# A change to a kernel

A Trainium2 kernel in Tile. Each change is traced through the code before it is run; then its result is given, and at the end why.

## The inputs

From the reference program:

~~~python
D_MODEL = 1024
BATCH = 1
SEQ = 256
DEPTH = 2
HEAD_DIM = 64
N_HEADS_A = 8
N_HEADS_B = 8
N_HEADS_C = 8
N_HEADS_D = 8
MOBA_BLOCK = 256
MOBA_TOPK = 3
MOBA_Q_CHUNK = 32
DILATED_BRANCHES = ((128, 1), (512, 4), (2048, 16))
Q_BLOCK = 128
MLA_Q_RANK = 256
MLA_KV_RANK = 256
MLA_NOPE_DIM = 64
MLA_ROPE_DIM = 32
MLA_V_DIM = 64
ROPE_THETA = 10000.0
REL_BUCKETS = 32
REL_MAX_DIST = 2048
D_FF = 2816
CONV_WIDTH = 3
NORM_EPS = 1e-6
N_EVEN = (DEPTH + 1) // 2
N_ODD = DEPTH // 2
AB_IN = 3 * HEAD_DIM * (N_HEADS_A + N_HEADS_B)
AB_OUT = HEAD_DIM * (N_HEADS_A + N_HEADS_B)
CD_IN = MLA_Q_RANK + MLA_KV_RANK + MLA_ROPE_DIM + 3 * HEAD_DIM * N_HEADS_D
CD_OUT = MLA_V_DIM * N_HEADS_C + HEAD_DIM * N_HEADS_D
N_META = 16
EPS = 1e-6
A_HEADS = 4
A_HEAD_DIM = 64
A_WIDTH = A_HEADS * A_HEAD_DIM
A_DECAY_RANK = 64
A_ICLR_RANK = 64
A_GATE_RANK = 128
A_GN_EPS = 64e-5
A_DECAY_SCALE = 0.6065306597126334
A_TOTAL = 3 * A_WIDTH + 2 * A_DECAY_RANK + 2 * A_ICLR_RANK + A_GATE_RANK
def setup_inputs(seed=0):
    out = dict(first_inputs(seed))
    for name, value in second_inputs(seed + 1).items():
        if name != "x":
            out[name + "_2"] = value
    return out
def setup_inputs(seed=0):
    import zlib
    import numpy as np
    out = dict(_drawn_inputs(seed))
    spreads = {}
    factors = {'mla_q_norm_g': 8.0,
     'ffn_conv_b': 2.738,
     'rw_gn_g_2': 5.429,
     'rw_gn_b_2': 5.88,
     'gl_norm_g_2': 5.336,
     'norm2_g_2': 3.317,
     'final_g_2': 2.76}
    for name, (base, spread) in spreads.items():
        noise = np.random.default_rng([zlib.crc32(name.encode()), seed]).standard_normal(out[name].shape)
        drawn = base * np.exp(spread * noise) if base else spread * noise
        out[name] = jnp.asarray(drawn.astype(out[name].dtype))
    for name, factor in factors.items():
        out[name] = (out[name] * factor).astype(out[name].dtype)
    return out
~~~

## The kernel

This version passes the check below. Parts that the changes do not touch are left out, as marked.

~~~python
import numpy as np
L, S, D, KD = 272, 256, 1024, 8
FF, FFE, NE, CAP = 2816, 1408, 16, 34
def _c(a):
    return np.ascontiguousarray(a)
def _cols(v):
    return np.asarray(v).reshape(-1, 128).T
def _slab(w):
    k, n = w.shape
    return w.reshape(k // 128, 128, n).transpose(1, 0, 2)
def _chunks(w, groups):
    return np.concatenate([_slab(w[:, g]).reshape(128, -1) for g in groups], axis=1)
# ... lines 13 to 36 left out
def constants():
# ... lines 38 to 44 left out
        ("iota", np.tile(np.arange(1, CAP + 1), (128, 1))),
# ... lines 46 to 61 left out
    oh = np.zeros((32, 384), f32)
    ok = (d >= 0) & (d < S)
    oh[_t5_bucket(np.maximum(d, 0)), np.arange(384)] = ok
    base_a = np.where(ok, 0.0, -1e30)
    mult = (d <= 128).astype(int) + ((d % 4 == 0) & (d <= 512)) + ((d % 16 == 0) & (d <= 2048))
# ... lines 67 to 85 left out
    lv = {}
    for dd in range(2):
        f = (lambda a, b: a < b) if dd == 0 else (lambda a, b: a > b)
        g = (lambda a, b: a <= b) if dd == 0 else (lambda a, b: a >= b)
        parts = [g(pq, q64), f(pq, q64)]
# ... lines 91 to 104 left out
    items.append(("gs", np.tile(np.concatenate([t % 64 != 0, t % 64 != 63]), (128, 1))))
# ... lines 106 to 111 left out
def prep(I):
# ... lines 113 to 162 left out
    for l in range(2):
        for j in range(11):
            c = slice(256 * j, 256 * j + 256)
# ... lines 166 to 169 left out
    wo = np.asarray(I["w_out_2"]).reshape(2, 8, 128, D)
    units = []
    for ks in OUT_PASS:
        w = wo[:, ks].transpose(0, 2, 1, 3)
        n = 1024 // len(ks)
        units += [w[..., c:c + n].reshape(2, 128, 1024) for c in range(0, D, n)]
    A["w_out2"] = _c(np.stack(units, 1))
    eg = [_r(0, 512), _r(512, 1024), _r(1024, 1408)]
    for n in ("1", "3"):
        e = np.asarray(I[f"e_w{n}_2"]).reshape(2, NE, 8, 128, FFE).transpose(0, 1, 3, 2, 4)
        o = np.empty((2, NE, 128, 8 * FFE), np.float32)
        off = 0
        for g in eg:
            m = 8 * len(g)
            o[..., off:off + m] = e[..., g].reshape(2, NE, 128, m)
            off += m
        A[f"ew{n}"] = o
    A["ew2"] = _c(np.asarray(I["e_w2_2"]).reshape(2, NE, 11, 128, D).transpose(0, 1, 3, 2, 4))
    return A
HID = 3
BIGL = 1
HALVES = 2
FZ = (8.0, 4.0, 6.0, 3.0, 3.0)
UPK = 1
# ... lines 194 to 202 left out
HRB = 3
DSQ = 3
# ... lines 205 to 216 left out
RW = 'tile'
# ... lines 218 to 243 left out
from collections import deque
from contextlib import ExitStack
import concourse.bass as bass
import concourse.tile as tile
from concourse import mybir
F32 = mybir.dt.float32
F32R = mybir.dt.float32r
I32 = mybir.dt.int32
AF = mybir.ActivationFunctionType
# ... lines 253 to 258 stand in the diff
    def add(self, gen):
        self.q.append(gen)
        return gen
    def later(self, gen):
        if gen in self.q:
            self.q.remove(gen)
        self.q.append(gen)
    def __call__(self, us):
# ... lines 267 to 284 left out
    def finish(self, gen=None):
        if gen is not None and gen in self.q:
            self.q.remove(gen)
            self.q.appendleft(gen)
        while self.q and (gen is None or gen in self.q):
            for _ in self.q[0]:
# ... lines 291 to 293 left out
class Kit:
    def __init__(self, ctx, tc, A, O):
# ... lines 296 to 299 left out
        self.fill = Fill()
        self.ps = ctx.enter_context(tc.tile_pool(reuse_waits=RW, name="ps", bufs=8, space=bass.MemoryType.PSUM))
        self.keep = ctx.enter_context(tc.tile_pool(reuse_waits=RW, name="keep", bufs=1))
        self.tiny = ctx.enter_context(tc.tile_pool(reuse_waits=RW, name="tiny", bufs=4))
        self.x = self.keep.tile([128, KD, L], F32, name="x")
        self.ca = self.keep.tile([128, CONST["cst_a"].shape[1]], F32, name="ca")
        self.nc.scalar.dma_start(out=self.ca, in_=A["cst_a"])
        self.ident = self.cst("ident")
        self.ones = self.cst("ones")
    def widen(self, ctx, name, n, side="left", ring=None, size=4096, parts=1):
        ring = self.extras if ring is None else ring
        for i in range(n):
            pool = ctx.enter_context(self.tc.tile_pool(reuse_waits=RW, name=f"{name}_{i}", bufs=parts, side=side))
            ring.append((pool, size // parts, parts))
            ctx.callback(lambda: ring.pop())
    def cst(self, name):
        o, n = CA[name]
        return self.ca[:, o:o + n]
    def bank(self, name="bank"):
        return self.ps.tile([128, 512], F32, name=name, tag="bank")
    def slot(self, slot, src, n):
        pool, size, parts = slot
        ts = []
        for i in range(parts):
            t = pool.tile([128, size], F32, name="w")
            m = n // parts
            self.last = self.nc.sync.dma_start(out=t[:, :m], in_=src[:, i * m:i * m + m])
            ts.append(t)
        return ts
    def load(self, src, n=4096):
        self.turn += 1
        return self.slot(self.extras[(self.turn - 1) % len(self.extras)], src, n)[0]
    def mm(self, out, lhsT, rhs, start=True, stop=True):
        self.nc.tensor.matmul(out, lhsT, rhs, start=start, stop=stop, skip_group_check=True)
# ... lines 334 to 337 left out
    def split(self, src, a, into=None):
        n = src.shape[1] * src.shape[2]
        hi, lo = into or [self.hl.tile([128, 1024], F32R, name=i) for i in ("whi", "wlo")]
        v = lambda t: t.rearrange("p (a b) -> p a b", a=a)
        self.nc.scalar.activation(v(hi[:, :n]), src, AF.Copy)
        self.splits += 1
        (self.nc.gpsimd if self.splits in self.pool_share else self.nc.vector).tensor_tensor(v(lo[:, :n]), src, v(hi[:, :n].bitcast(F32)),
                                                                   op=OP.subtract)
        return v(hi[:, :n]), v(lo[:, :n])
    def units(self, thunks, ahead=1):
        todo, ready = deque(thunks), deque()
        while todo or ready:
            while todo and len(ready) <= ahead:
                src = todo.popleft()()
                ready.append(self.split(src, src.shape[1]))
            yield ready.popleft()
    def cols(self, src, ms, nk=KD, width=512):
        box = []
        def one(m):
# ... lines 357 to 360 left out
    def rows(self, src):
        box = []
        def one(i):
# ... lines 364 to 367 left out
    def tr(self, out, in_, n=None):
        k = in_.shape[0]
        self.nc.tensor.transpose(out, in_, self.ident[:k, :k] if n is None else n)
    def tr_mm(self, out, in_, n):
        self.mm(out, in_, n)
    def rstd(self, ps_cols, n, scale, eps=EPS):
        nc = self.nc
        v = self.tiny.tile([128, 24], F32, name="rv")
        nc.vector.tensor_scalar(v[:, :n], ps_cols, scale, eps, op0=OP.mult, op1=OP.add)
        r = self.tiny.tile([128, 24], F32, name="rr")
        nc.gpsimd.tensor_tensor(r[:, :n], v[:, :n], self.cst("half")[:, :n], op=OP.pow)
        return r
    def add_squares(self, st, k, sq):
        j = 32 * (k % 4)
        self.mm(st[j:j + 32, :sq.shape[1]], self.ones[:, 0:32], sq, start=k < 4, stop=k >= 4)
    def token_sums(self, st, tiles, g4):
        self.nc.scalar.activation(g4, st[:, :g4.shape[1]], AF.Copy)
        out = self.bank()
        for t, t0 in enumerate(tiles):
            self.mm(out[:, t:t + 1], g4[:, t0:t0 + 128], self.ones[:, 0:1], start=t == 0)
        return out
def first_block(K, tap):
    tc, nc, A, fill = K.tc, K.nc, K.A, K.fill
    x = K.x
    T0 = 16
    two = lambda t: (t[0], t[1])
    with ExitStack() as cx:
        K.widen(cx, "wp", RING)
        K.hl = cx.enter_context(tc.tile_pool(reuse_waits=RW, name="hl1", bufs=HL1))
        P1 = cx.enter_context(tc.tile_pool(reuse_waits=RW, name="p1", bufs=1))
# ... lines 398 to 403 left out
        work = cx.enter_context(tc.tile_pool(reuse_waits=RW, name="wk1", bufs=1))
# ... lines 405 to 408 left out
        MIXW = [None]
# ... lines 410 to 457 left out
        def pair_sums(st, p, src, dve=False):
            sq = squares()
# ... lines 460 to 486 left out
        def post_norm(st, z, last=False):
            fill(100.0)
            with tc.high_priority(offset=HP1):
                bc = scale_of(st)
                st = K.bank()
                for p in range(4):
# ... lines 493 to 495 left out
                    if last:
                        for k in (2 * p, 2 * p + 1):
                            sq = squares().rearrange("p a b -> p (a b)")[:, :L]
# ... lines 499 to 546 left out
        def scores_soft(sc_ps, G, n, biases, scale):
# ... lines 548 to 556 left out
            pr = MIXW[0].tile([128, 512], F32, name="pr")
# ... lines 558 to 584 left out
        def attend(score, bias, scale, v, base, oT, m0, waits):
# ... lines 586 to 604 left out
            fill(waits)
            p1 = front(1)
            fill(waits)
            back(0, p0)
            p2 = front(2)
            fill(waits)
            back(1, p1)
            fill(waits)
            back(2, p2)
        def even_mixer(hT, oT, cy, bias):
            P = cy.enter_context(tc.tile_pool(reuse_waits=RW, name="even", bufs=1))
# ... lines 616 to 650 left out
        def odd_mixer(hT, oT, cy, c1v):
            P = cy.enter_context(tc.tile_pool(reuse_waits=RW, name="odd", bufs=1))
            WO = cy.enter_context(tc.tile_pool(reuse_waits=RW, name="oddw", bufs=1))
# ... lines 654 to 662 left out
            def strict(t, m, h, G):
                dg = t[:, m * h:m * h + m].rearrange("p (a q) -> p a q", a=G)
                nc.gpsimd.affine_select(dg, dg, pattern=[[0, G], [1, 128]], compare_op=OP.is_gt, fill=0.0,
                                        base=0, channel_multiplier=-1)
# ... lines 667 to 705 left out
            def mla_projs():
# ... lines 707 to 721 left out
                sq = []
# ... lines 723 to 737 left out
                g4 = squares()[:, 0]
# ... lines 739 to 762 left out
                cq = [t[:, 0:2] for t in cn]
                for g in range(2):
                    w = next(us)
                    for i in range(2):
                        ps = K.bank()
                        for m in range(2):
                            c0 = 256 * i + 128 * m
# ... lines 770 to 773 left out
                        gs = slice(4 * g + 2 * i, 4 * g + 2 * i + 2)
# ... lines 775 to 782 left out
                wk = []
                for c0 in (0, 64):
                    src = ukv(wbox[0])[:, :, :, c0:c0 + 64]
# ... lines 786 to 792 left out
                for i in range(2):
                    ps = K.bank()
                    for m in range(2):
                        c0 = 128 * (2 * i + m)
# ... lines 797 to 867 left out
        def conv_ffn(l, hT, gp, cy):
            P = cy.enter_context(tc.tile_pool(reuse_waits=RW, name="ffn", bufs=1))
# ... lines 870 to 900 left out
            gs = {}
            def up(c):
                ps = K.bank("up")
                ws = [next(us) for _ in range(2)] if c == 0 and UPK else None
# ... lines 905 to 956 left out
        def bias_table(BP, BG, BD):
# ... lines 958 to 965 left out
            gs = BG.tile([16, 384], F32, name="gs")
# ... lines 967 to 972 left out
            src = bass.AP(tensor=ap.tensor, offset=ap.offset, ap=[[1, 128], [384, 16], [1, 256]])
            return hk, src
        for l in range(2):
            with ExitStack() as cm:
                MP = cm.enter_context(tc.tile_pool(reuse_waits=RW, name="mixp", bufs=1))
                hT = [MP.tile([128, KD, S], F32R, name=f"hT{i}") for i in range(2)]
                oT = [MP.tile([128, KD, S], F32R, name=f"oT{i}") for i in range(2)]
                with ExitStack() as cy:
                    MIXW[0] = cy.enter_context(tc.tile_pool(reuse_waits=RW, name="mixw", bufs=4))
                    K.widen(cy, f"wm{l}", (EXM0, 0)[l])
                    if l == 0:
                        BP = cy.enter_context(tc.tile_pool(reuse_waits=RW, name="bpre", bufs=1))
                        BD = cy.enter_context(tc.tile_pool(reuse_waits=RW, name="bdr", bufs=1, space=bass.MemoryType.DRAM))
                        with tc.tile_pool(reuse_waits=RW, name="bg", bufs=1) as BG:
# ... lines 987 to 1000 left out
                    else:
                        C = cy.enter_context(tc.tile_pool(reuse_waits=RW, name="oddc", bufs=1))
# ... lines 1003 to 1014 left out
                src = A["ab_out" if l == 0 else "cd_out"]
                us = K.units(K.cols(src[0], range(4)) + K.cols(src[1], range(4)))
                fill.add(ADA[l, 2])
                nst = out_proj(us, oT, gp, cm.enter_context(tc.tile_pool(reuse_waits=RW, name="zp", bufs=1)))
            tap(f"xm{l}", x)
            with ExitStack() as cy:
                FP = cy.enter_context(tc.tile_pool(reuse_waits=RW, name="ffp", bufs=1))
# ... lines 1022 to 1031 left out
                if l == 0:
                    fill.add(ADA[1, 1])
            tap(f"xf{l}", x)
        fill.finish()
        K.hl = None
        return nst
def square_sums(K, sq, st, n, k):
    K.nc.scalar.activation(sq, K.x[:, k], AF.Square)
    K.add_squares(st, n, sq)
def second_block(K, tap, st=None):
    tc, nc, A, fill = K.tc, K.nc, K.A, K.fill
    x = K.x
    DEC = 0.6065306597126334
    with ExitStack() as c2x:
        P2 = c2x.enter_context(tc.tile_pool(reuse_waits=RW, name="p2", bufs=1))
        v2 = P2.tile([128, A["vec2"].shape[1]], F32, name="v2")
# ... lines 1048 to 1051 left out
        def derive(l, T):
# ... lines 1053 to 1064 left out
            ls = T.tile([128, 2, 64], F32, name="lsc")
            for i in range(2):
                nc.vector.tensor_tensor_reduce(ls[:, i], dl[:, 128 * i:128 * i + 64], dl[:, 128 * i + 64:128 * i + 128],
                                               scale=1.0, scalar=0.0, op0=OP.mult, op1=OP.add,
                                               accum_out=lam[:, i:i + 1])
            with ExitStack() as ci:
                if K.gelu is not None:
                    ci.enter_context(tc.issue_after(K.gelu.ins))
                nc.scalar.activation(lam[:, 0:2], lam[:, 0:2], AF.Exp)
            nc.vector.scalar_tensor_tensor(lam[:, 2:3], lam[:, 0:1], lam_init(l), lam[:, 1:2], op0=OP.add,
                                           op1=OP.subtract)
# ... lines 1076 to 1080 left out
        with tc.tile_pool(reuse_waits=RW, name="p2d", bufs=1) as T2:
            derived = [derive(l, T2) for l in range(2)]
        def token_scale(st, g4):
            r = K.rstd(K.token_sums(st, (0, 128, 144), g4)[:, 0:3], 3, 1.0 / (32 * D))
            return bcast_tok(lambda t, p: r[p, t:t + 1], 128)
        TT3 = ((0, slice(0, 128), 128, 0), (1, slice(0, 128), 128, 128), (2, slice(96, 128), 32, 240))
        def bcast_tok(col, width):
            b = K.bank()
            for t, r, n, c0 in TT3:
                K.tr(b[:, c0:c0 + n], col(t, r).to_broadcast([n, 128]), K.ident if t < 2 else K.ident[96:128, 96:128])
            return b[:, 0:L]
        def bcast_pair(pool, cols, w=None):
            w = pool.tile([128, 3, 2, 64], F32, name="bcw") if w is None else w
            nc.vector.tensor_copy(w, cols[:, :, :, None].to_broadcast([128, 3, 2, 64]))
            b = K.bank()
            for t, r, n, c0 in TT3:
                K.tr(b[:, c0:c0 + n], w[r, t].rearrange("p a b -> p (a b)"), K.ident if t < 2 else K.ident[96:128, 96:128])
            return b[:, 0:L]
        def proj(w, c0, n, uT, width):
            ps = K.bank()
            for k in range(KD):
                K.mm(ps[:n, :L], w[:, k * width + c0:k * width + c0 + n], uT[:, k], start=k == 0, stop=k == KD - 1)
            return ps
        def norm_split(nts, gcols, dst, st):
            bc = token_scale(st, nts[:, 0])
            for k in range(KD):
# ... lines 1107 to 1109 left out
                (nc.gpsimd if k % 3 == 1 else nc.vector).tensor_tensor(dst[1][:, k], t, dst[0][:, k].bitcast(F32),
                                                                        op=OP.subtract)
        def proj3(w, n, uT):
            ps = K.bank()
            for k in range(KD):
                K.mm3(ps[:n, :L], (w[0][:, k], w[1][:, k]), (uT[0][:, k], uT[1][:, k]), k == 0, k == KD - 1)
            return ps
        def unit3(w, n, uT):
            ps = K.bank()
            for k in range(KD):
                K.mm3(ps[:n, :L], (w[0][:, k], w[1][:, k]), (uT[0][:, k], uT[1][:, k]), k == 0, k == KD - 1)
                if k % UK == UK - 1:
                    yield 0.35 * UK
            return ps
        def mixer(l, mixT, swr, cm, ce, nst):
# ... lines 1125 to 1135 stand in the diff
            def unit_load(src):
                t = HR.tile([128, 1024], F32, name="w")
                nc.sync.dma_start(out=t[:, :src.shape[1]], in_=src)
                return t
            def cs(name, r=slice(0, 128)):
                o, n = C2[name]
                return c2[r, o:o + n]
            hw, hka, lam, sbl, sc_ = derived[l]
            tune = TUNE[l]
            P = cm.enter_context(tc.tile_pool(reuse_waits=RW, name="mxp", bufs=1))
# ... lines 1146 to 1151 left out
            cd = P.tile([128, CONST["cst_d"].shape[1]], F32, name="cd")
# ... lines 1153 to 1158 left out
            def group_stats(st, hp, sq):
                for t, t0 in enumerate((0, 128, 144)):
                    K.mm(st[:, 4 * t + 2 * hp:4 * t + 2 * hp + 2], sq[:, t0:t0 + 128], K.cst("hb"))
            def five(R):
                return [R.tile([128, 320], F32, name=f"s{i}") for i in range(5)]
            def project(R, box):
# ... lines 1165 to 1191 left out
                def others():
# ... lines 1193 to 1204 left out
                    def turned(h, raw):
                        pt = K.bank()
                        K.tr(pt[:, 0:128], raw[:, 0:128])
                        K.tr(pt[:, 128:256], raw[:, 128:256])
                        K.tr(pt[0:16, 256:384], raw[:, 256:272])
                        hs = slice(128 * h, 128 * h + 128)
                        nc.scalar.activation(dvt[:, :, hs], pt[:, 0:256].rearrange("p (a n) -> p a n", a=2), AF.Copy)
                        nc.vector.tensor_copy(dvl[:, hs], pt[0:16, 256:384])
                    for kind, i in list(tune["order"]) + [("end", 0)]:
                        while (kind, i) == tune["order"][-2] and len(wouts) < 8:
                            yield None
                        if kind != "end":
                            ps = yield from unit3(next(us), 32 if kind == "gad" else 128, uT)
                        after = None
                        if kind == "s":
# ... lines 1220 to 1223 left out
                            if i == 8:
                                nc.scalar.activation(gd, gd, AF.Tanh, scale=0.5)
                                nc.vector.tensor_scalar(gd, gd, 0.5, 0.5, op0=OP.mult, op1=OP.add)
                        elif kind == "gq":
                            nc.scalar.activation(gq[:, :L], ps[:, :L], AF.Copy, scale=32 ** -0.5)
# ... lines 1229 to 1263 left out
                def knorm(hp):
# ... lines 1265 to 1267 left out
                    sq = R.tile([128, L], F32, name="sqh")
# ... lines 1269 to 1353 left out
            def gla_decay(R, gq, gk, gad):
                f5 = five(R)
                la, ab = [f5[0], f5[2]], [f5[3], f5[4]]
# ... lines 1357 to 1392 left out
            HB, HK = [H[1], H[0]], [H[0], H[1]]
            def chains(R, hp, box):
                Q = [slice(32 * i, 32 * i + 32) for i in range(4)]
# ... lines 1396 to 1450 left out
                for lv in range(1, 5):
                    wp = K.bank()
# ... lines 1453 to 1474 left out
                    T = Tn
# ... lines 1476 to 1478 left out
                ab = [(2, 3), (1, 0)]
# ... lines 1480 to 1485 left out
                wp = K.bank()
# ... lines 1487 to 1521 left out
                for d in DS:
                    hr, c0 = HB[d], 1 - d
# ... lines 1524 to 1592 left out
            def gla(Q, box):
# ... lines 1594 to 1596 left out
                small = Q.tile([128, 640], F32, name="gsm", tag="vT")
# ... lines 1598 to 1656 left out
                sq = [small[:, 320:320 + L], DF.tile([128, L], F32, name="dsq", bufs=DSQ)]
# ... lines 1658 to 1685 left out
            def diff(E, box):
# ... lines 1687 to 1689 left out
                def scores(item):
# ... lines 1691 to 1704 left out
                    for c in range(2):
                        nc.scalar.activation(e[:, c], bk[c][:, :L], AF.Exp, scale=0.125, bias=mx[:, 2 + c:3 + c],
                                             accum_out=sm[:, c:c + 1])
# ... lines 1708 to 1743 left out
                def sums(h):
                    st = K.bank()
                    sq = E.tile([128, L], F32, name="dsq", bufs=DSQ)
# ... lines 1747 to 1792 left out
            def weave(gens, box):
                gens = {g: [0.0, f, b] for g, f, b in zip(gens, (*tune["lat"], 1.0), (*tune["late"], 0.0))}
                now = owed = 0.0
                while gens:
                    box["now"] = now
                    ready = [g for g, t in gens.items() if t[0] <= now]
                    if not ready or owed > 0:
                        us = fill.piece()
# ... lines 1801 to 1826 left out
            cb = cm.enter_context(ExitStack())
            Q0 = cb.enter_context(tc.tile_pool(reuse_waits=RW, name="mxq", bufs=1))
            AR, KB = ([[Q0.tile([128, 5, 2, 64], F32, name=f"{n}{hp}{d}") for d in range(2)] for hp in range(2)]
                      for n in ("AR", "KB"))
            vT = Q0.tile([128, 2, 320], F32, name="vT")
            c1, c0 = ExitStack(), ExitStack()
            R1 = c1.enter_context(tc.tile_pool(reuse_waits=RW, name="rw1", bufs=1, side="right"))
            prep, rest, us = project(c0.enter_context(tc.tile_pool(reuse_waits=RW, name="mxs", bufs=1)), box)
            def first():
# ... lines 1836 to 1839 left out
                WO = cm.enter_context(tc.tile_pool(reuse_waits=RW, name="wo", bufs=8, side="right"))
# ... lines 1841 to 1844 left out
            def second():
                yield from prep(0)
                yield from rest()
                c0.close()
                R0 = cb.enter_context(tc.tile_pool(reuse_waits=RW, name="rw0", bufs=1))
                yield from chains(R0, 0, box)
                yield from close(R0, 0, box)
            parts = {}
            def halves(n):
                ks = OUT_PASS[tune["passes"][n]]
                if n < 2:
                    ts = [Q0.tile([128, 2, 320], F32R, name=f"o{i}", tag=f"AR{1 - n}{i}")[:, :, :L] for i in range(2)]
                else:
                    if 2 not in parts:
                        mix = [U.tile([128, 4, L], F32R, name=m, tag=f"u{i}") for i, m in enumerate(("mh", "ml"))]
                        for i in range(2):
                            parts[2 + i] = [t[:, 2 * i:2 * i + 2] for t in mix]
                    ts = parts[n]
                parts[n] = ts
                for i, k in enumerate(ks):
                    src = mixT[:, k] if k < 6 else box["og"][:, k - 6]
                    nc.scalar.activation(ts[0][:, i], src, AF.Copy)
                    nc.vector.tensor_tensor(ts[1][:, i], src, ts[0][:, i].bitcast(F32), op=OP.subtract)
# ... lines 1868 to 1870 left out
                    while not all(("out", k) in box for k in ks) or ("out", 1 - n) not in box and n < 2 or (
                            n == 2 and "units" not in box):
                        yield None
                    halves(n)
                    box["halves", n] = box["now"] + tune["halves"]
                    yield 0.0, 0.0
            def add_out(n, st=None):
                ks, (mh, ml) = OUT_PASS[tune["passes"][n]], parts[n]
# ... lines 1879 to 1887 stand in the diff
                        ps = K.bank()
                        c = slice(128 * m - c0, 128 * m - c0 + 128)
                        for i, k in enumerate(ks):
                            K.mm3(ps[:, :L], [t[:, i, c] for t in w], (mh[:, i], ml[:, i]), i == 0, i == len(ks) - 1)
                        nc.vector.tensor_tensor(x[:, m], x[:, m], ps[:, :L], op=OP.add)
                        if st is not None:
                            sq = DF.tile([128, L], F32, name="dsq", bufs=DSQ)
                            nc.scalar.activation(sq, x[:, m], AF.Square)
                            late.append((m, sq))
# ... lines 1897 to 1904 left out
                        yield None
                    yield from add_out(n)
            fill.add(outs())
            with ExitStack() as co:
                if MS:
                    co.enter_context(tc.manual_schedule(engines={mybir.EngineType.PE, mybir.EngineType.SP} if MS > 1 else {mybir.EngineType.PE}))
                weave([first(), second(), done("gla", gla(Q0, box)), done("diff", diff(DF, box)), early_halves()], box)
                box["now"] = math.inf
# ... lines 1913 to 1919 stand in the diff
            return st
        def experts(l, ce, uT, swr, st, big, small):
            E = ce.enter_context(tc.tile_pool(reuse_waits=RW, name="ex", bufs=1))
            hid = [E.tile([128, 512], F32, name=f"hid{i}") for i in range(HID)]
            utok = E.tile([128, 2, D], F32, name="utok")
            utl = E.tile([128, 256], F32, name="utl")
# ... lines 1926 to 1945 stand in the diff
                nc.vector.tensor_tensor(aff_s, aff_s, r[:, 0:3, None].to_broadcast([128, 3, 16]), op=OP.mult)
                nc.scalar.activation(aff_s, aff_s, AF.Exp)
                s = X.tile([128, 3], F32, name="rsum")
# ... lines 1949 to 2033 stand in the diff
                ring.rotate(-1)
                ts = K.slot(slot, src, m * n)
                c = m // len(ts)
                return lambda i: ts[i // c][:, i % c * n:i % c * n + n]
            def up(ex, e, j, n, off):
                ws = [weights(A[m][l, e, :, off:off + 8 * n], 8, n) for m in ("ew1", "ew3")]
                pu = K.bank()
                r = slice(CAP * (e % 4), CAP * (e % 4) + CAP)
                for k in range(KD):
                    for i, w in enumerate(ws):
                        K.mm(pu[64 * i:64 * i + CAP, :n], xs[:, e // 4 % 2, k, r], w(k), start=k == 0, stop=k == KD - 1)
                hb = hid[turn[0] % HID]
                turn[0] += 1
                nc.scalar.activation(hb[0:CAP, :n], pu[0:CAP, :n], AF.Copy)
                nc.vector.tensor_copy(hb[64:64 + CAP, :n], pu[64:64 + CAP, :n])
                ex["hid", j] = hb
            def turned(ex, j, n):
                pt, nf, hb = K.bank(), n // 128, ex.pop(("hid", j))
                for f in range(nf):
                    K.tr(pt[:, 128 * f:128 * f + 128], hb[:, 128 * f:128 * f + 128])
                pv = pt[:, :n].rearrange("p (f c) -> p f c", f=nf)
                sl = Y.tile([128, 4, CAP], F32, name="sl")
# ... lines 2056 to 2068 stand in the diff
                    ex["py"] = K.bank()
                py = ex["py"]
                w = weights(A["ew2"][l, e, :, f0:f0 + n].rearrange("p f n -> p (f n)"), n, 1024)
                for f in range(n):
                    for i in range(2):
                        K.mm(py[64 * i:64 * i + CAP, :], ex["hT"][:, f0 + f], w(f)[:, 512 * i:512 * i + 512],
                             start=f0 + f == 0, stop=f0 + f == 10)
                if f0 + n == 11:
                    ys = ex["ys"] = Y.tile([128, 512], F32, name="ys")
                    nc.scalar.activation(ys[0:CAP], py[0:CAP], AF.Copy)
                    nc.vector.tensor_copy(ys[64:64 + CAP], py[64:64 + CAP])
            def scatter(ex, nst=None):
                late = deque()
                for n, k in enumerate((0, 4, 1, 5, 2, 6, 3, 7)):
                    r = slice(64 * (k // 4), 64 * (k // 4) + CAP)
                    pc = K.bank()
                    K.mm(pc[:, :L], ex["ys"][r, 128 * (k % 4):128 * (k % 4) + 128], ex["pe"][r])
                    nc.vector.tensor_tensor(x[:, k], x[:, k], pc[:, :L], op=OP.add)
                    if nst is not None:
                        sq = hid[n % HID][:, :L]
                        nc.scalar.activation(sq, x[:, k], AF.Square)
                        late.append((nst, n, sq))
                        if len(late) > HID - 1:
                            K.add_squares(*late.popleft())
                while late:
                    K.add_squares(*late.popleft())
# ... lines 2095 to 2102 stand in the diff
                    if prev is not None:
                        scatter(prev)
# ... lines 2105 to 2112 stand in the diff
                    turned(ex, 2, widths[2])
                    down(ex, e, 4, 4)
                    for f0, n in ((8, 3),) if e < NE - 1 else ((8, 1), (9, 1), (10, 1)):
                        down(ex, e, f0, n)
                    prev = ex
                nst = K.bank("nst")
                scatter(prev, nst)
            return nst
        if st is None:
# ... lines 2122 to 2124 left out
        for l in range(2):
            with ExitStack() as ce:
                MT = ce.enter_context(tc.tile_pool(reuse_waits=RW, name="mt", bufs=1))
                mixT = MT.tile([128, KD, L], F32, name="mixT")
                swr = MT.tile([128, 160], F32, name="swr")
                nc.sync.dma_start(out=swr, in_=A["sw"][l, :, SW["router"]:])
                rw = swr[:, 0:128].rearrange("p (k e) -> p k e", k=KD)
                nc.vector.tensor_tensor(rw, rw, vec(l, "n2", 8)[:, :, None].to_broadcast([128, KD, NE]), op=OP.mult)
                with ExitStack() as cq:
# ... lines 2134 to 2145 stand in the diff
        with ExitStack() as cf:
            F = cf.enter_context(tc.tile_pool(reuse_waits=RW, name="fin", bufs=1))
            o = F.tile([128, KD, S], F32, name="o")
            bc = token_scale(st, F.tile([128, L], F32, name="g4"))
            for k in range(KD):
                nc.vector.scalar_tensor_tensor(o[:, k], x[:, k, 16:], v2[:, 2 * V2["n"] + k:2 * V2["n"] + k + 1],
                                               bc[:, 16:], op0=OP.mult, op1=OP.mult)
                if k % 2 == 1:
                    nc.sync.dma_start(out=K.O["out"].rearrange("p (k s) -> p k s", k=KD)[:, k - 1:k + 1],
                                      in_=o[:, k - 1:k + 1])
def program(tc, A, O):
    with ExitStack() as ctx:
        K = Kit(ctx, tc, A, O)
        quiet = lambda name, t: None
        second_block(K, quiet, first_block(K, quiet))
def kernel(**inputs):
# ... lines 2162 to 2165 left out
    A = {k[3:]: nc.dram_tensor(k, v.shape, F32, kind="ExternalInput").ap() for k, v in arrays.items()}
# ... lines 2167 to 2171 left out
    return _c(y.transpose(2, 1, 0).reshape(1, S, D))
~~~

## The check

Each version is built for the chip and then run in the instruction-level simulator with its race detector on. The run must end, and the outputs must be finite and agree with the reference within bounds. A version can fail by a data race, a semaphore race, a deadlock, NaN or inf, wrong values, a read of memory that it has not written, or a refusal by the build. The simulator fills memory that was never written with NaN and refuses most reads of bytes that still belong to an earlier tile. Tile gives a tile its slot at its first write; tiles of one tag take their slots in the order in which the code first writes them, while other ready work may be reordered; a deadlock over slots is found when the kernel is built. The race detector takes semaphore waits and drains, with what follows from them, as order. Queue order serves between TensorE's matmuls and transposes, except in the row-tile case below; on another engine it does not order a compute instruction's write after an earlier compute instruction's read, whatever the distance. It also counts as data races, when nothing orders them, two engines on one PSUM bank and 32-partition quadrant, reads included; two matmuls from different row tiles of one tiling mode into one bank and quadrant; and two Pool instructions in which different Q7 cores both read or both write the same 16 partitions, the cores being counted from each operand's start partition. A wait on an engine's compute instruction covers its earlier compute instructions. Most reads of SBUF or PSUM bytes last written under another tensor's name are refused, padding included.

## Change 1, to the kernel above

~~~diff
--- before.py
+++ after.py
@@ -253,6 +253,11 @@
 OP = mybir.AluOpType
 AX = mybir.AxisListType
 EPS = 1e-6
+BF16 = mybir.dt.bfloat16
+RING2 = [("a", 0, "right", 1), ("b", 0, "right", 1), ("c", 0, "right", 2), ("d", 0, "right", 2), ("e", 0, "right", 1),
+         ("f", 1, "right", 1), ("g", 1, "right", 1), ("h", 0, "right", 1), ("i", 0, "left", 1), ("j", 0, "left", 1),
+         ("k", 1, "left", 1)]
+BIGS, SMALLS = (2, 3, 4, 5, 1, 0, 6, 7), (0, 1, 2)
 class Fill:
     def __init__(self):
         self.q, self.debt = deque(), 0.0
@@ -1125,11 +1130,11 @@
             H = [slice(0, 64), slice(64, 128)]
             ch = lambda t: t.rearrange("p (c t) -> p c t", t=64)
             c5 = lambda t: t.rearrange("p (c n) -> p c n", c=5)
-            HR = cm.enter_context(tc.tile_pool(reuse_waits=RW, name="wh", bufs=HRB))
             U = cm.enter_context(tc.tile_pool(reuse_waits=RW, name="mxu", bufs=1))
             uT = [U.tile([128, KD, L], F32R, name=f"u{i}") for i in range(2)]
             K.hl = cm.enter_context(tc.tile_pool(reuse_waits=RW, name="hl2", bufs=HL2))
             DF = cm.enter_context(tc.tile_pool(reuse_waits=RW, name="df", bufs=1))
+            HR = cm.enter_context(tc.tile_pool(reuse_waits=RW, name="wh", bufs=HRB))
             M = cm.enter_context(tc.tile_pool(reuse_waits=RW, name="mx", bufs=1))
             c2 = M.tile([128, CONST["cst_2"].shape[1]], F32, name="c2")
             nc.sync.dma_start(out=c2, in_=A["cst_2"])
@@ -1879,9 +1884,11 @@
                 n = 1024 // len(ks)
                 late = deque()
                 def routed(m, sq):
-                    K.add_squares(st[0], m, sq)
-                    j = 32 * (m % 4)
-                    K.mm(st[1][j:j + 32, :L], swr[:, 16 * m:16 * m + 32], x[:, m], start=m < 4, stop=m >= 4)
+                    for t, t0 in enumerate((0, 128, 144)):
+                        K.mm(st[:, t:t + 1], sq[:, t0:t0 + 128], K.ones[:, 0:1], start=m == t == 0, stop=m == 7)
+                    for t, t0 in enumerate((0, 128, 144)):
+                        K.mm(st[:, 16 * t + 16:16 * t + 32], x[:, m, t0:t0 + 128], swr[:, 16 * m:16 * m + 16],
+                             start=False, stop=m == 7)
                 for c0 in range(0, D, n):
                     w = [t.rearrange("p a (k n) -> p (a k) n", k=len(ks)) for t in next(us)]
                     for m in range(c0 // 128, (c0 + n) // 128):
@@ -1913,7 +1920,7 @@
                 fill.finish()
                 halves(3)
                 cb.close()
-                st = K.bank(), K.bank()
+                st = K.bank("rst")
                 for _ in add_out(3, st):
                     pass
             K.hl, K.pool_share = None, ()
@@ -1926,20 +1933,43 @@
             aff_s = E.tile([128, 3, 16], F32, name="aff")
             affT = E.tile([16, L], F32, name="affT")
             slT = E.tile([16, L], F32, name="slT")
-            oh = E.tile([128, 3, NE, CAP], F32, name="oh")
-            with ExitStack() as ct:
-                X = ct.enter_context(tc.tile_pool(reuse_waits=RW, name="exr", bufs=1))
-                st, lt = st
-                g4, ls = (X.tile([128, L], F32, name=n) for n in ("g4", "rls"))
-                sums = K.token_sums(st, (0, 128, 144), g4)
+            first = E.tile([128, 3, CAP], F32, name="ohf")
+            X = ce.enter_context(tc.tile_pool(reuse_waits=RW, name="exr", bufs=1))
+            Y = ce.enter_context(tc.tile_pool(reuse_waits=RW, name="exw", bufs=2))
+            io = K.cst("iota")
+            xs = uT.rearrange("p k n -> p (k n)").rearrange("p (g k n) -> p g k n", g=2, k=KD)
+            widths = (512, 512, 384)
+            wk = X.tile([128, L], F32, name="wk")
+            before = [X.tile([128, n], BF16, name=f"bef{t}") for t, n in enumerate((128, 256, L))]
+            for t, (m, t0) in enumerate(zip(before, (0, 128, 144))):
+                n = m.shape[1]
+                nc.gpsimd.memset(m, 1.0)
+                nc.gpsimd.affine_select(m, m, pattern=[[-1, n]], compare_op=OP.is_gt, fill=0.0, base=t0,
+                                        channel_multiplier=1)
+            own = before[2][96:112, 240:256]
+            nc.gpsimd.affine_select(own, own, pattern=[[-1, 16]], compare_op=OP.not_equal, fill=1024.0, base=0,
+                                    channel_multiplier=1)
+            slz = X.tile([16, 4, 2, 16], F32, name="slz")
+            nc.gpsimd.memset(slz, 0.0)
+            for t in hid:
+                nc.gpsimd.memset(t, 0.0)
+            def four(out, col):
                 for j in range(4):
-                    K.mm(sums[32 * j:32 * j + 32, 3:4], g4[:, 240:272], K.ones[:, 0:1], start=False)
-                r = K.rstd(sums[:, 0:4], 4, 1.0 / (32 * D))
-                nc.vector.tensor_copy(ls, lt[:, :L])
-                lg = K.bank()
-                for t, t0 in enumerate((0, 128, 144)):
-                    K.mm(lg[:, 16 * t:16 * t + 16], ls[:, t0:t0 + 128], swr[:, 144:160], start=t == 0)
-                lv = lg[:, 0:48].rearrange("p (t e) -> p t e", t=3)
+                    K.mm(out[32 * j:32 * j + 32], K.ident[96:128, 96:128], col[96:128])
+            sl_ = X.tile([128, 3, 16], F32, name="st")
+            def router():
+                r = K.rstd(st[:, 0:3], 3, 1.0 / D)
+                lv = st[:, 16:64].rearrange("p (t e) -> p t e", t=3)
+                pl = K.bank()
+                pus = [[K.bank() for _ in range(2)] for _ in range(2)]
+                for q in range(2):
+                    for k in range(4):
+                        for t in range(2):
+                            K.tr(pus[q][t][:, 128 * k:128 * k + 128], x[:, 4 * q + k, 128 * t:128 * t + 128])
+                for k in range(KD):
+                    j = 32 * (k % 4)
+                    K.tr_mm(pl[j:j + 32, 128 * (k // 4):128 * (k // 4) + 128], x[:, k, 240:272], K.ident)
+                four(pl[:, 256:257], r[:, 2:3])
                 m = X.tile([128, 3], F32, name="rm")
                 nc.vector.tensor_reduce(m, lv, axis=AX.X, op=OP.max)
                 nc.vector.tensor_tensor(aff_s, lv, m[:, :, None].to_broadcast([128, 3, 16]), op=OP.subtract)
@@ -1949,85 +1979,108 @@
                 nc.vector.tensor_reduce(s, aff_s, axis=AX.X, op=OP.add)
                 nc.vector.reciprocal(s, s)
                 nc.vector.tensor_tensor(aff_s, aff_s, s[:, :, None].to_broadcast([128, 3, 16]), op=OP.mult)
+                row = bcast_tok(lambda t, p: aff_s[p, t, 0:1], 128)
                 pa = K.bank()
                 K.tr(pa[0:16, 0:128], aff_s[:, 0])
                 K.tr(pa[0:16, 128:256], aff_s[:, 1])
                 K.tr(pa[0:16, 240:272], aff_s[96:128, 2], K.ident[96:128, 96:128])
+                cnt = X.tile([128, 3, 2], F32, name="cnt")
+                rank = X.tile([128, 4], F32, name="rank")
+                for t in (2, 0, 1):
+                    n = before[t].shape[1]
+                    a = aff_s[:, t, 0:1]
+                    nc.vector.scalar_tensor_tensor(wk, row, a, K.ones[:, 0:1].to_broadcast([128, L]), op0=OP.is_gt,
+                                                   op1=OP.mult, accum_out=cnt[:, t, 0:1])
+                    nc.vector.scalar_tensor_tensor(wk[:, :n], row[:, :n], a, before[t], op0=OP.is_equal, op1=OP.mult,
+                                                   accum_out=cnt[:, t, 1:2])
+                    if t != 0:
+                        ts = slice(2, 3) if t == 2 else slice(0, 2)
+                        nc.vector.tensor_tensor(rank[:, ts], cnt[:, ts, 0], cnt[:, ts, 1], op=OP.add)
+                    if t == 2:
+                        pr = K.bank()
+                        four(pr[:, 0:1], rank[:, 2:3])
+                for t in range(2):
+                    nc.vector.tensor_scalar(first[:, t], io, 1.0, rank[:, t:t + 1], op0=OP.subtract, op1=OP.is_equal)
+                nc.vector.tensor_copy(rank[:, 3:4], pr[:, 0:1])
+                nc.vector.tensor_scalar(first[:, 2], io, 1.0, rank[:, 3:4], op0=OP.subtract, op1=OP.is_equal)
+                r4 = X.tile([128, 1], F32, name="r4")
+                nc.vector.tensor_copy(r4, pl[:, 256:257])
+                for q in range(2):
+                    for t in range(2):
+                        nc.scalar.activation(utok[:, t, 512 * q:512 * q + 512], pus[q][t], AF.Copy, scale=r[:, t:t + 1])
+                nc.scalar.activation(utl, pl[:, 0:256], AF.Copy, scale=r4)
                 nc.scalar.activation(affT, pa[0:16, :L], AF.Copy)
-                pl = K.bank()
+            def gather_first():
                 for q in range(2):
-                    pus = [K.bank() for _ in range(2)]
-                    for k in range(4):
+                    pg = K.bank()
+                    for i in range(4):
+                        k = 4 * q + i
                         for t in range(2):
-                            K.tr(pus[t][:, 128 * k:128 * k + 128], x[:, 4 * q + k, 128 * t:128 * t + 128])
-                    for t in range(2):
-                        nc.scalar.activation(utok[:, t, 512 * q:512 * q + 512], pus[t], AF.Copy, scale=r[:, t:t + 1])
-                for k in range(KD):
-                    j = 32 * (k % 4)
-                    K.tr_mm(pl[j:j + 32, 128 * (k // 4):128 * (k // 4) + 128], x[:, k, 240:272], K.ident)
-                nc.scalar.activation(utl, pl[:, 0:256], AF.Copy, scale=r[:, 3:4])
-                wk = X.tile([16, L], F32, name="wk")
+                            K.mm(pg[:, CAP * i:CAP * i + CAP], utok[:, t, 128 * k:128 * k + 128], first[:, t],
+                                 start=t == i == 0, stop=False)
+                    for i in range(4):
+                        K.mm(pg[:, CAP * i:CAP * i + CAP], utl[32 * i:32 * i + 32, 128 * q:128 * q + 128],
+                             first[32 * i:32 * i + 32, 2], start=False)
+                    nc.vector.tensor_tensor(xs[:, 0, 4 * q:4 * q + 4, 0:CAP],
+                                            pg[:, 0:4 * CAP].rearrange("p (k c) -> p k c", k=4),
+                                            n2[:, 4 * q:4 * q + 4, None].to_broadcast([128, 4, CAP]), op=OP.mult)
+            def choose():
                 t8 = X.tile([16, 8], F32, name="t8")
+                w = wk[0:16]
                 for rnd in range(5):
-                    src = affT if rnd == 0 else wk
+                    src = affT if rnd == 0 else w
                     nc.vector.max(t8, src)
                     if rnd < 4:
-                        nc.vector.match_replace(wk, t8, src, -1.0)
+                        nc.vector.match_replace(w, t8, src, -1.0)
                 v34 = t8[:, 1:2]
-                gt, eq, cq = (X.tile([16, L], F32, name=n) for n in ("rgt", "req", "rcq"))
-                slz = X.tile([16, 4, 2, 16], F32, name="slz")
-                nc.gpsimd.memset(slz, 0.0)
-                for t in hid:
-                    nc.gpsimd.memset(t, 0.0)
-                one = X.tile([16, L], F32, name="rone")
-                nc.gpsimd.memset(one, 1.0)
+                gt, cq = (X.tile([16, L], F32, name=n) for n in ("rgt", "rcq"))
+                one = K.ones[0:16, 0:1].to_broadcast([16, L])
                 nc.vector.tensor_scalar(gt, affT, v34, None, op0=OP.is_gt)
                 nc.vector.tensor_tensor_scan(cq, one, gt, 0.0, op0=OP.mult, op1=OP.add)
-                nc.vector.tensor_scalar(eq, affT, v34, None, op0=OP.is_equal)
-                nc.vector.tensor_tensor_scan(slT, one, eq, cq[:, L - 1:L], op0=OP.mult, op1=OP.add)
-                nc.vector.tensor_tensor(slT, slT, eq, op=OP.mult)
+                nc.vector.tensor_scalar(w, affT, v34, None, op0=OP.is_equal)
+                nc.vector.tensor_tensor_scan(slT, one, w, cq[:, L - 1:L], op0=OP.mult, op1=OP.add)
+                nc.vector.tensor_tensor(slT, slT, w, op=OP.mult)
                 nc.vector.copy_predicated(slT, gt.bitcast(I32), cq)
                 nc.gpsimd.tensor_copy(slz[:, :, 1], slT[:, None, 256:272].to_broadcast([16, 4, 16]))
+            def slots():
                 ps = K.bank()
                 K.tr(ps[:, 0:16], slT[:, 0:128])
                 K.tr(ps[:, 16:32], slT[:, 128:256])
                 K.tr(ps[:, 32:48], slz.rearrange("p a b n -> p (a b n)"))
-                io = K.cst("iota")
-                sl_ = X.tile([128, 3, 16], F32, name="st")
                 nc.vector.tensor_copy(sl_, ps[:, 0:48].rearrange("p (t e) -> p t e", t=3))
-                for g in range(4):
-                    gs = slice(4 * g, 4 * g + 4)
-                    for t in range(3):
-                        nc.vector.tensor_tensor(oh[:, t, gs], io[:, None, :].to_broadcast([128, 4, CAP]),
-                                                sl_[:, t, gs, None].to_broadcast([128, 4, CAP]), op=OP.is_equal)
-            Y = ce.enter_context(tc.tile_pool(reuse_waits=RW, name="exw", bufs=2))
-            xs = uT.rearrange("p k n -> p (k n)").rearrange("p (g k n) -> p g k n", g=2, k=KD)
-            widths = (512, 512, 384)
+            hots = {}
+            def hot(g):
+                hots[g] = oh = Y.tile([128, 3, 4, CAP], F32, name="oh")
+                for t in range(3):
+                    nc.vector.tensor_tensor(oh[:, t], io[:, None, :].to_broadcast([128, 4, CAP]),
+                                            sl_[:, t, 4 * g:4 * g + 4, None].to_broadcast([128, 4, CAP]),
+                                            op=OP.is_equal)
             n2 = vec(l, "n2", 8)
-            def gather(g, k0):
-                hot = [oh[:, t, 4 * g:4 * g + 4].rearrange("p e c -> p (e c)") for t in range(3)]
+            def gather(g, k0, c0=0):
+                hot = [hots[g][:, t].rearrange("p e c -> p (e c)")[:, c0:] for t in range(3)]
+                n = 4 * CAP - c0
                 pg = [K.bank() for _ in range(2)]
                 for i in range(2):
                     for q in range(2):
                         k = k0 + i + 4 * q
                         for t in range(2):
-                            K.mm(pg[i][:, 136 * q:136 * q + 136], utok[:, t, 128 * k:128 * k + 128], hot[t],
+                            K.mm(pg[i][:, n * q:n * q + n], utok[:, t, 128 * k:128 * k + 128], hot[t],
                                  start=t == q == 0, stop=False)
                 for q in range(2):
                     for i in range(2):
                         j = 32 * (k0 + i)
-                        K.mm(pg[i][:, 136 * q:136 * q + 136], utl[j:j + 32, 128 * q:128 * q + 128], hot[2][j:j + 32],
+                        K.mm(pg[i][:, n * q:n * q + n], utl[j:j + 32, 128 * q:128 * q + 128], hot[2][j:j + 32],
                              start=False)
                 for q in range(2):
                     for i in range(2):
                         k = k0 + i + 4 * q
-                        o, ps = xs[:, g % 2, k], pg[i][:, 136 * q:136 * q + 136]
+                        o, ps = xs[:, g % 2, k, c0:], pg[i][:, n * q:n * q + n]
                         if i == 0:
                             nc.scalar.activation(o, ps, AF.Copy, scale=n2[:, k:k + 1])
                         else:
                             nc.vector.tensor_scalar(o, ps, n2[:, k:k + 1], None, op0=OP.mult)
             turn = [0]
-            rings = deque(big[2:] + big[:2]), deque(small)
+            rings = deque(big), deque(small)
             def weights(src, m, n):
                 ring = rings[m * n < 4096]
                 slot = ring[0]
@@ -2056,13 +2109,21 @@
                 nc.scalar.activation(sl[:, :nf], pv[:, :, 0:CAP], AF.Silu)
                 nc.vector.tensor_tensor(ex["hT"][:, 4 * j:4 * j + nf], sl[:, :nf], pv[:, :, 64:64 + CAP], op=OP.mult)
             def places(ex, e):
-                sp = K.bank()
-                K.mm(sp[:, :L], K.ident[0:16, e:e + 1].to_broadcast([16, 128]), slT)
-                ap = K.bank()
+                sp, ap = K.bank(), K.bank()
                 K.mm(ap[:, :L], K.ident[0:16, e:e + 1].to_broadcast([16, 128]), affT)
-                ab = Y.tile([128, L], F32, name="ab")
+                ab = Y.tile([128, L], F32, name="ab", bufs=1)
                 nc.scalar.activation(ab, ap[:, :L], AF.Copy)
                 ex["pe"] = Y.tile([128, L], F32, name="pe")
+                if e == 0:
+                    for i in range(2):
+                        r = slice(64 * i, 64 * i + CAP)
+                        for t in range(2):
+                            K.tr_mm(sp[r, 128 * t:128 * t + 128], first[:, t], K.ident)
+                        K.tr_mm(sp[r, 256:288], first[0:32, 2], K.ident[0:32, 0:32])
+                        nc.vector.tensor_tensor(ex["pe"][r, 0:256], sp[r, 0:256], ab[r, 0:256], op=OP.mult)
+                        nc.vector.tensor_tensor(ex["pe"][r, 256:L], sp[r, 272:288], ab[r, 256:L], op=OP.mult)
+                    return
+                K.mm(sp[:, :L], K.ident[0:16, e:e + 1].to_broadcast([16, 128]), slT)
                 nc.vector.scalar_tensor_tensor(ex["pe"], sp[:, :L], K.cst("iotap"), ab, op0=OP.is_equal, op1=OP.mult)
             def down(ex, e, f0, n):
                 if f0 == 0:
@@ -2095,8 +2156,9 @@
             offs = [8 * sum(widths[:j]) for j in range(3)]
             prev = None
             with tc.manual_schedule(engines={mybir.EngineType.PE}):
-                for k0 in (0, 2):
-                    gather(0, k0)
+                router()
+                gather_first()
+                choose()
                 for e in range(NE):
                     ex = {"hT": Y.tile([128, 11, CAP], F32, name="hT")}
                     up(ex, e, 0, widths[0], offs[0])
@@ -2105,8 +2167,15 @@
                     up(ex, e, 1, widths[1], offs[1])
                     turned(ex, 0, widths[0])
                     places(ex, e)
+                    if e == 0:
+                        slots()
+                    if e % 4 == 1 and e < NE - 4 or e == 0:
+                        hot((e + 3) // 4)
                     up(ex, e, 2, widths[2], offs[2])
                     turned(ex, 1, widths[1])
+                    if e == 0:
+                        for k0 in (0, 2):
+                            gather(0, k0, CAP)
                     if e % 4 in (1, 2) and e < NE - 4:
                         gather(e // 4 + 1, 2 * (e % 4 - 1))
                     down(ex, e, 0, 4)
@@ -2134,12 +2203,10 @@
                     st = mixer(l, mixT, swr, cq, ce, st)
                 tap(f"mix{l}", mixT)
                 big, small = [], []
-                K.widen(ce, f"wr{l}", 2, "right", big)
-                K.widen(ce, f"wn{l}", 1, "right", big)
-                K.widen(ce, f"wp{l}", 2, "right", big, parts=2)
-                K.widen(ce, f"wq{l}", 2, "right", big)
-                K.widen(ce, f"wl{l}", BIGL, ring=big)
-                K.widen(ce, f"ws{l}", 3, ring=small, size=3072)
+                for n, ring, side, parts in RING2:
+                    K.widen(ce, f"w{n}{l}", 1, side, (big, small)[ring], (4096, 3072)[ring], parts)
+                big = [big[i] for i in BIGS]
+                small = [small[i] for i in SMALLS]
                 tap(f"hm{l}", x)
                 st = experts(l, ce, mixT, swr, st, big, small)
             tap(f"he{l}", x)
~~~

### Trace

1. Hunks in order.
- Constants: BF16, RING2 (11 pools), BIGS, SMALLS.
- mixer: pool "wh" is opened after "df".
- `routed`: squares and router logits go token-major into one bank `st`, columns 0:3 and 16:64.
- `st = K.bank("rst")`: one bank in place of two.
- experts head: `oh` leaves E. New tiles are `first`, `wk` [128,272] and `before` (bf16). X now lives in `ce`. `four` is new.
- `router`: banks pl, pus x4, row, pa, pr; rank counts for expert 0.
- `gather_first`: bank pg, writes `xs[:, 0, :, 0:34]`.
- `choose`, `slots`, `hot`: top-34 selection split up; `oh` per group in Y (bufs 2).
- `gather`: offset c0.
- `rings`: order comes from BIGS.
- `places`: a branch for e == 0; `ab` bufs=1.
- Expert loop: new call order under the PE manual schedule.
- Weight pools are built from RING2.

2. `routed` accumulation. Only m=0, t=0 has start, and its output spans 128 partitions. The Trainium skill, "PSUM — Partial Sum Buffer", states that such a matmul clears the written-bits of the whole bank on the quadrants it writes, and that later matmuls overwrite where the bit is clear. At m=0, columns 1, 2 and 16:64 therefore overwrite, and m=1..7 add. The scale changes from 1/(32D) to 1/D, matching a single ones column. `swr[:, 16m:16m+16]` ends at 128 for m=7. All these matmuls use the full 128 rows. This step closes.

3. Bank count in `router`, tag "bank" with 8 slots. Live banks are st, pl and pus x4, which makes 6. `row` is the seventh and `pa` the eighth. `pr` is the ninth. st is last read by the subtract on `lv`, which precedes `aff_s` and so precedes `row`. `pr` takes that slot. The pg banks can take the slots of pus or pa, which are released by ScalarE copies that depend only on `r` and on PE work already issued. No cycle forms.

4. `before` masks. The condition t0 + p − j > 0 keeps columns j earlier than token t0+p.
- Tile 0 needs j < 128, tile 1 needs j < 256, tile 2 needs j < 272, and the widths match.
- `own` covers partitions 96:112 (tokens 240..255) and columns 240:256.
- If the channel index counts from the operand's start, the diagonal receives 1024. The is_equal against the token's own value then pushes the duplicated tokens to rank ≥ 1024, outside `io − 1` = 0..33.
- 1024 is exact in bf16.
- The Trainium skill does not say whether that index is relative.

The cores also matter here. Counted from start partition 96, core 0 reads and writes partitions 96..111. In the earlier select on `before[2]`, core 6 handled them. Both instructions touch the same tile as write then read, so Tile places a wait between them. A concurrent Pool instruction on another tile over the same partitions remains a possible report, ranked below a certain one.

5. `four` and `pl`. The four matmuls all take lhsT from partitions 96:128, which is one row tile, and write four different quadrants. In `pl`, column 256 is written after the full-row `tr_mm` outputs in columns 0:256. Every matmul has start=True, which clears bits and not data, and nothing accumulates. `pl` is then read by VectorE (`r4`) and by ScalarE (`utl`), and the second read depends on `r4`, so they are ordered.

6. Rank values. `rank` is the count of greater values plus the count of equal earlier ones. `first` tests io − 1 == rank, giving slots 0..33. `rank[:, 0:2]` is summed at t=1, after cnt for t=0 exists. `rank[:, 3]` holds the ranks of tokens 240..271 on all four quadrants. The slot order differs from `choose`, but expert 0 uses `first` in both `gather_first` and `places`, so it is self-consistent.

7. `gather_first`, first loop, q=0. For i=0..3 and t=0,1, full-row matmuls write pg columns 0:34, 34:68, 68:102 and 102:136 on all 128 partitions. Start is set only on the first. The values are sound.

8. `gather_first`, second loop: `K.mm(pg[:, CAP*i:CAP*i+CAP], utl[32*i:32*i+32, ...], first[32*i:32*i+32, 2], start=False)`.
- i=0: operands on partitions 0:32, row tile 0, K=32, M=128, output pg[0:128, 0:34].
- i=1: partitions 32:64, row tile 1, output pg[0:128, 34:68].
- i=2: row tile 2, columns 68:102.
- i=3: row tile 3, columns 102:136.

All four share one tiling mode, one bank and all four quadrants, and are issued back to back. Is anything ordering them? Queue order between TensorE instructions does not serve across row tiles of one tiling mode in one bank and quadrant. Tile gives two TensorE instructions queue order only. No other engine reads pg between them, so no semaphore chain links i=0 to i=1. The Trainium skill's PSUM page states that different row tiles may not access one bank at once, and that software must synchronise them. The check counts such a pair per bank and quadrant, so disjoint columns do not help.

The existing `gather` avoids this case: `pg[i]` receives only row tile k0+i, one bank per row tile. The new code drops that separation. The conflict occurs at l=0, q=0, on every schedule.

9. `places` at e=0 adds one small matmul per half, both from rows 0:32, which is a single row tile. `sp[r, 272:288]` holds tokens 256..271. Only rows 0:34 and 64:98 of `pe` are written, and `scatter` reads exactly `ex["pe"][r]`. `sp` rows are written before they are read.

10. Later order.
- `hot(0)` runs at e=0 after `slots()`. `gather(0, k0, 34)` then fills xs columns 34:136 with n=102, before `up` at e=1 reads 34:68.
- `hot(1)`, `hot(2)` and `hot(3)` run at e=1, 5 and 9, each ahead of its gathers. Two slots suffice, since hots[g] is last read two gathers later.
- `choose` reuses `wk[0:16]` for eq only after `v34` is fixed in `t8`.
- `n2` is bound before `gather_first` is called.

11. Space. RING2 has 8 big and 3 small pools. The earlier count was 7 + BIGL = 8 big and 3 small, the same bytes. `oh` falls from 6528 B to 2 × 1632 B, and `ab` loses 1088 B. X now persists at a few KiB with eq, one, g4 and ls gone. The total depends on lines left out and cannot be formed, but the net change is small.

12. Weighing. The build is expected to succeed, since steps 3 and 11 show no cycle and no clear overflow. The row-tile conflict of step 8 is certain and is met at the first `gather_first`. The Pool concern of step 4 is only possible and is of the same class. The forecast is a data race on bank pg.

Verdict before the run: it fails with a data race (chance of passing: 10 in 100).

### Result

The version failed with a data race.

~~~text
PsumBankConflict: PSUM bank conflict (core 0): PE WRITE(bank_11849) and the earlier PE WRITE(bank_11849) both use PSUM bank 5, partitions 0-31, and nothing orders them: the earlier instruction is PE instruction #7427 and engine PE is only synchronized with PE instructions through #7418. PSUM collision: two Tensor Engine matmuls from different row tiles (stationary operands at SBUF partitions 0 and 32, tiling mode 32x128) write the same PSUM bank quadrant (partitions 0-127 and 0-127) without ordering. The PE array runs different row tiles of one tiling mode concurrently; on trn2 this is NRT error 1004 (PSUM_COLLISION) at 4 or more fp32 columns per matmul and silently wrong sums at 1-2 columns.
Prior Instruction I-11858 :  PE Matmult out=[dt.float32@bank_11849_set:[[512, 128], [1, 34]]] in=[dt.float32@ohf_11740_set+68:[[102, 32], [1, 34]], dt.float32@utl_11736_set:[[256, 32], [1, 128]]] start_tensor_calc=False stop_tensor_calc=True tile_size=(32, 128) tile_position=(0, 0) 
Current Instruction I-11859 :  PE Matmult out=[dt.float32@bank_11849_set+34:[[512, 128], [1, 34]]] in=[dt.float32@ohf_11740_set+3332:[[102, 32], [1, 34]], dt.float32@utl_11736_set+8192:[[256, 32], [1, 128]]] start_tensor_calc=False stop_tensor_calc=True tile_size=(32, 128) tile_position=(32, 0) 
~~~

## Trying a fix

Step 8 found it: I-11858 and I-11859 are i=0 and i=1 of the second loop of `gather_first`, tile_position (0, 0) and (32, 0), both into bank_11849 in columns 0:34 and 34:68. The repair tried is to give each row tile its own bank, and `gather`'s layout serves: `pg[i]` takes only row tile `k0 + i`, for both q.

~~~diff
--- before.py
+++ after.py
@@ -2012,17 +2012,22 @@
                 nc.scalar.activation(affT, pa[0:16, :L], AF.Copy)
             def gather_first():
-                for q in range(2):
-                    pg = K.bank()
-                    for i in range(4):
-                        k = 4 * q + i
-                        for t in range(2):
-                            K.mm(pg[:, CAP * i:CAP * i + CAP], utok[:, t, 128 * k:128 * k + 128], first[:, t],
-                                 start=t == i == 0, stop=False)
-                    for i in range(4):
-                        K.mm(pg[:, CAP * i:CAP * i + CAP], utl[32 * i:32 * i + 32, 128 * q:128 * q + 128],
-                             first[32 * i:32 * i + 32, 2], start=False)
-                    nc.vector.tensor_tensor(xs[:, 0, 4 * q:4 * q + 4, 0:CAP],
-                                            pg[:, 0:4 * CAP].rearrange("p (k c) -> p k c", k=4),
-                                            n2[:, 4 * q:4 * q + 4, None].to_broadcast([128, 4, CAP]), op=OP.mult)
+                for k0 in (0, 2):
+                    pg = [K.bank() for _ in range(2)]
+                    for i in range(2):
+                        for q in range(2):
+                            k = k0 + i + 4 * q
+                            for t in range(2):
+                                K.mm(pg[i][:, CAP * q:CAP * q + CAP], utok[:, t, 128 * k:128 * k + 128], first[:, t],
+                                     start=t == q == 0, stop=False)
+                    for q in range(2):
+                        for i in range(2):
+                            j = 32 * (k0 + i)
+                            K.mm(pg[i][:, CAP * q:CAP * q + CAP], utl[j:j + 32, 128 * q:128 * q + 128],
+                                 first[j:j + 32, 2], start=False)
+                    for q in range(2):
+                        for i in range(2):
+                            k = k0 + i + 4 * q
+                            nc.vector.tensor_scalar(xs[:, 0, k, 0:CAP], pg[i][:, CAP * q:CAP * q + CAP],
+                                                    n2[:, k:k + 1], None, op0=OP.mult)
             def choose():
                 t8 = X.tile([16, 8], F32, name="t8")
~~~

Each bank now receives one row tile, and its next tenant waits for the VectorE reads of it. Four banks are taken in place of two, from slots whose readers depend only on work already issued, so no slot cycle is expected. Columns 0:68 are overwritten at first touch after the one start, and the sums are unchanged. The remaining risk is a fault that this one hid, in the `own` mask, the branch for e == 0 or later timing. Chance of passing: 84 in 100.

The patched version passed the check.

The run confirms that one bank per row tile ends the conflict and that the values agree; the patched version was not run on a chip. The patch cures the fault and adds no explicit wait. It takes four banks in place of two, and eight `tensor_scalar` calls replace two `tensor_tensor` calls. The changed path for expert 0 stays whole, and the printed code shows no other place to mend.

## Why change 1 failed

The rule that decides the case is in the Trainium skill, "PSUM — Partial Sum Buffer": different row tiles may not access one bank at once, and software must synchronise them. Before the change, `gather` served group 0 too, and its `pg = [K.bank() for _ in range(2)]` kept the tail matmuls of the two row tiles apart. A chip would be harmed: that page reports error 1004 from 4 fp32 columns per matmul, and these write 34.

The trace in hindsight. Step 8 decided it and named the pair that the run reported. Step 11's figures for `oh` hold on recount: 3 × 16 × 34 × 4 = 6528 and 3 × 4 × 34 × 4 = 1632. Step 10's column ranges also hold. Step 11's space total rested on left-out lines; the build placed the tiles. Step 4 left open whether the channel index is relative. The patched version changes only `gather_first`, so it keeps the `own` select: no Pool race was reported and the outputs agreed in the simulator.

To carry over. When a change packs several matmuls with K below 128 into one PSUM tile, list each one's operand start partition and its output bank and quadrants. Matmuls from two row tiles of one tiling mode that would write the same bank and quadrant need separate banks or quadrants, operands moved to one row tile, or a wait or an explicit drain between them, even with disjoint columns.
